# A change to a kernel

A Trainium2 kernel in raw Bass. Each change is traced through the code before it is run; then its result is given, and at the end why.

## The inputs

From the reference program:

~~~python
D_MODEL = 1024
BATCH = 1
SEQ = 512
DEPTH = 1
CHUNK = 64
MIX_WIDTH = D_MODEL
CONV_W = MIX_WIDTH // 2
LRU_W = MIX_WIDTH - CONV_W
N_CONV_HEADS = 8
N_LRU_HEADS = 8
CONV_HD = CONV_W // N_CONV_HEADS
LRU_HD = LRU_W // N_LRU_HEADS
SHORT_CONV_K = 3
LRU_CONV_K = 4
LRU_C = 8.0
N_IN = 3 * CONV_W + 2 * LRU_W
PEER_HEADS = 8
PEER_TOPK = 16
N_KEYS = 128
N_EXPERTS = N_KEYS * N_KEYS
PEER_DK = 128
PEER_DK_HALF = PEER_DK // 2
PEER_BLOCK = 128
EPS = 1e-6
MIX_WIDTH_2 = D_MODEL
MOBA_WIDTH = MIX_WIDTH_2 // 2
MOBA_HEAD_DIM = 64
MOBA_HEADS = MOBA_WIDTH // MOBA_HEAD_DIM
MOBA_BLOCK = 256
MOBA_TOPK = 3
QUERY_CHUNK = 128
GDN_WIDTH = MIX_WIDTH_2 - MOBA_WIDTH
GDN_HEAD_DIM = 128
GDN_HEADS = GDN_WIDTH // GDN_HEAD_DIM
GDN_CONV = 4
GDN_CHUNK = 64
IN_SPLITS = (MOBA_WIDTH,) * 4 + (GDN_WIDTH,) * 4 + (GDN_HEADS, GDN_HEADS)
IN_WIDTH = sum(IN_SPLITS)
RMS_EPS = 1e-6
NEG_INF = -1e30
_drawn_inputs = setup_inputs
def setup_inputs(seed=0):
    out = dict(first_inputs(seed))
    for name, value in second_inputs(seed + 1).items():
        if name != "x":
            out[name + "_2"] = value
    return out
def setup_inputs(seed=0):
    import zlib
    import numpy as np
    out = dict(_drawn_inputs(seed))
    spreads = {}
    factors = {'norm1_g': 3.989, 'b_r': 8.0, 'b_i': 8.0, 'gn_a': 7.615, 'gn_b': 7.588, 'norm2_g': 5.241}
    for name, (base, spread) in spreads.items():
        noise = np.random.default_rng([zlib.crc32(name.encode()), seed]).standard_normal(out[name].shape)
        drawn = base * np.exp(spread * noise) if base else spread * noise
        out[name] = __import__('jax').numpy.asarray(drawn.astype(out[name].dtype))
    for name, factor in factors.items():
        out[name] = (out[name] * factor).astype(out[name].dtype)
    return out
~~~

## The kernel

This version passes the check below. Parts that the changes do not touch are left out, as marked.

~~~python
from contextlib import ExitStack
import concourse.bass as bass
from concourse import mybir
P = 128
D = 1024
KC = D // P
T = 512
TB = T // P
F32 = mybir.dt.float32
F32R = mybir.dt.float32r
U32 = mybir.dt.uint32
ALU = mybir.AluOpType
# ... lines 13 to 15 left out
HEADS = 8
# ... lines 17 to 20 left out
SPLIT = 2
# ... lines 22 to 42 left out
GH = 4
LEVELS = 7
MH = 8
def second_block_steps():
    steps = []
    slots = iter(range(MH * TB + 4))
    def attend():
        i = next(slots, None)
        if i is None:
            return
        if i >= 4:
            steps.append(("pv", i - 4))
        if 3 <= i < MH * TB + 3:
            steps.append(("turn", i - 3))
        if i < MH * TB:
            steps.append(("logits", i))
        if 1 <= i <= MH * TB:
            steps.append(("probs", i - 1))
# ... lines 61 to 86 left out
    for level in range(LEVELS):
        for what, tb in (("M", 0), ("M", 1), ("X", 0), ("M", 2), ("X", 1), ("M", 3), ("X", 2), ("X", 3)):
            if what == "X":
                if fill < 32:
                    steps.append(("unit", fill))
                elif fill == 32:
                    steps += [("values", q) for q in range(TB)]
                    attend()
                elif not (level == 6 and tb % 2):
                    attend()
                fill += 1
            steps.append((what, level, tb))
            if (what, level, tb) in (("X", 5, 1), ("X", 6, 1)):
                steps.append(("tokens", level - 5))
            if what == "M" and 4 * level + tb + 2 < 4 * LEVELS:
# ... lines 102 to 117 stand in the diff
        if c:
            steps.append(("msum", c - 1))
    steps.append(("msum", KC - 1))
    return steps
STEPS2 = second_block_steps()
JOBS, READERS = {}, []
def _jobs():
    def job(name, readers=1):
        JOBS[name] = len(READERS)
        READERS.append(readers)
    for st in STEPS2:
        kind, n = st[0], st[1:]
# ... lines 130 to 142 left out
        if kind == "X":
            if n[0] < LEVELS - 1:
                job(("x", *n))
            job(("xt", *n))
        if kind == "tokens":
            job(("kt", *n), 2)
            job(("vt", *n))
        if kind == "solve":
            job(("wt", *n))
            job(("u", *n))
        if kind == "read" and n[0]:
            job(("ws", *n))
        if kind == "scan":
            job(("o", *n))
            if n[0] < TB - 1:
# ... lines 158 to 165 stand in the diff
        self.eng, self.sem, self.n, self.at = eng, sem, 0, None
    def post(self, ins):
        ins.then_inc(self.sem, 1)
        self.n += 1
        return self.n
    def wait(self):
        self.eng.wait_ge(self.sem, self.n if self.at is None else self.at + self.n)
    def link(self, ins):
        self.post(ins)
        self.wait()
def build(nc, A, out):
    with ExitStack() as ctx:
        def sb(name, shape, dt=F32):
            return ctx.enter_context(nc.sbuf_tensor(name, shape, dt))
        def sem(name):
            return ctx.enter_context(nc.semaphore(name))
        PS = ctx.enter_context(nc.psum_tensor("PS", [P, 8, 512], F32))
        xres = sb("xres", [P, KC, T])
        act_hi = sb("act_hi", [P, KC, T], F32R)
        act_lo = sb("act_lo", [P, KC, T], F32R)
# ... lines 186 to 188 left out
        ident = sb("ident", [P, P])
        ones = sb("ones", [P, P])
# ... lines 191 to 196 left out
        arena = sb("arena", [P, ARENA])
        used = {}
        def region(name, start, *shape, dt=None):
            n = 1
            for s in shape:
                n *= s
            assert start + n <= ARENA, (name, start + n)
            used[name] = (start, start + n)
            ap = arena[:, start:start + n]
            if dt is not None:
                ap = ap.bitcast(dt)
            if len(shape) == 2:
                ap = ap.rearrange("p (a b) -> p a b", a=shape[0])
            if len(shape) == 3:
                ap = ap.rearrange("p (a b c) -> p a b c", a=shape[0], b=shape[1])
            return ap
        def col(name, c=0, n=1):
            return cols[:, COLS[name] + c:COLS[name] + c + n]
        eps = small[:, 0:1]
# ... lines 216 to 234 left out
        sq = region("sq", 24600, 2, 512)
# ... lines 236 to 238 left out
        rinv = region("rinv", 27672, 1, 512)[:, 0, :]
# ... lines 240 to 246 left out
        S = region("S", 0, TB * HEADS * 2, N_KEYS)
# ... lines 248 to 269 left out
        cv = region("cv", 0, 12, T)
        th2 = region("th2", 6144, 2, T)
        AT = region("AT", 6144, TB, 512)
        IT = region("IT", 8192, TB, 512)
# ... lines 274 to 281 left out
        aq = region("aq", 18432, 4, T)
        ak = region("ak", 20480, 4, T)
        av = region("av", 22528, 4, T)
        masks = region("masks", 28184, LEVELS, P)
        ND = region("ND", 29080, 1, 512)[:, 0, :]
        state = region("state", 29592, 1, 512)[:, 0, :]
        cin = region("cin", 30104, 2, 516)
        az = region("az", 24600, 4, T)
        dz012 = region("dz012", 16896, 3, T)
        dz = [dz012[:, 0, :], dz012[:, 1, :], dz012[:, 2, :], region("dz3", 30104, 1, T)[:, 0, :]]
# ... lines 292 to 301 stand in the diff
            return small2[:, at:at + n]
        ba = cols2(0, 32)
        beta, dx, dax, dexp, dz_, dt1, dt2, dacc, rate = (cols2(32 + 16 * i, 16) for i in range(9))
        gcum = cols2(176, 48)
        egcum = cols2(224, 48)
# ... lines 307 to 313 stand in the diff
        def h4(ap):
            return ap.rearrange("p (h n) -> p h n", h=GH)
        def dram(name, shape):
            return nc.dram_tensor(name, shape, F32).ap()
        gates_d = dram("gates_d", [N_KEYS // QUAD, P, T // WT, QUAD * WT])
        gel_d = dram("gel_d", [N_KEYS // QUAD, P, QUAD, T])
# ... lines 320 to 333 left out
        sq_ready = sem("sq_ready")
        sq_used = sem("sq_used")
        sum_ready = sem("sum_ready")
        rms_ready = sem("rms_ready")
        rinv_ready = sem("rinv_ready")
        tmp_ready = sem("tmp_ready")
        ahi_ready = sem("ahi_ready")
# ... lines 341 to 380 left out
        bank_full = [sem(f"bank_full{b}") for b in range(2, 6)]
        bank_free = [sem(f"bank_free{b}") for b in range(2, 6)]
# ... lines 383 to 387 left out
        mean_ready = sem("mean_ready")
        rr_ready = sem("rr_ready")
        x1_ready = sem("x1_ready")
        z_done = sem("z_done")
# ... lines 392 to 397 stand in the diff
        cv_ready = sem("cv_ready")
        norm_ready = sem("norm_ready")
        ba_sb = sem("ba_sb")
# ... lines 401 to 416 left out
        wu_ready = sem("wu_ready")
        vn_ready = sem("vn_ready")
        o_ready = sem("o_ready")
# ... lines 420 to 432 left out
        def bank(*name):
            return 2 + JOBS[name] % 4
        def wait_full(eng, *name):
            n = JOBS[name]
            eng.wait_ge(bank_full[n % 4], n // 4 + 1)
        def wait_free(eng, *name):
            n = JOBS[name]
            if n >= 4:
                eng.wait_ge(bank_free[n % 4], sum(READERS[n % 4:n:4]))
# ... lines 442 to 445 left out
        def freed_by(name):
            n = JOBS[name]
            return sum(READERS[n % 4:n + 1:4])
        def full(ins, *name):
            ins.then_inc(bank_full[JOBS[name] % 4], 1)
        def freed(ins, *name):
            ins.then_inc(bank_free[JOBS[name] % 4], 1)
# ... lines 453 to 641 left out
        def _(pe):
            def linear(u, k, bank, r=None, split=None, order=range(KC), between=None):
                pe.wait_ge(lo_split, u + 1 if r is None else r + (u + 1))
                for i, c in enumerate(order):
                    if split is not None:
                        pe.wait_ge(alo_ready, split + i + 1)
                    for n, (w, x) in enumerate(((w_hi, act_hi), (w_lo, act_hi), (w_hi, act_lo))):
                        mm = pe.matmul(PS[:, bank, :], w[:, k % SPLIT, c * P:(c + 1) * P], x[:, c, :],
# ... lines 650 to 656 left out
            def square_sum(first, c, count, index, mat):
# ... lines 658 to 660 left out
                mm = pe.matmul(PS[:, 6 + index % 2, :], mat[:, :], sq[:, (first + c) % 2, :],
# ... lines 662 to 666 left out
            def ada_half(h):
                pe.wait_ge(ada_acc, h + 1)
                for n in range(4):
                    mm = pe.matmul(PS[:, 5, 4 * h + n:4 * h + n + 1], acc[:, h % 2, n * P:(n + 1) * P], ones[:, 0:1],
# ... lines 671 to 734 left out
            for n in range(TB * 4):
# ... lines 736 to 738 left out
                for e in range(2):
                    mm = pe.matmul(PS[:, 3 + n % 2, 256 * e:256 * e + 256], qT[:, 2 * hp + e, tb * P:(tb + 1) * P],
# ... lines 741 to 749 left out
            def gate_group(g, k, r=None, first=False):
# ... lines 751 to 754 left out
                for t in range(GROUP):
                    s = (GROUP * k + t) % ONEHOT
                    mm = pe.matmul(PS[:, 2 + k % 4, t * P:(t + 1) * P], hot_i[:, s, :], hot_j[:, s, :],
# ... lines 758 to 765 left out
            for k in range(8):
# ... lines 767 to 769 left out
                if k == 0:
                    for tb in range(TB):
# ... lines 772 to 774 left out
                        for n in range(3):
                            mm = pe.transpose(PS[:, 2, n * P:(n + 1) * P], routed_sb[tb][:, n, :], ident[:, :])
# ... lines 777 to 789 left out
            def experts(b, k, r=None, start=False, stop=False):
# ... lines 791 to 793 left out
                for c in range(KC):
                    for n, (w, x) in enumerate(((w_hi, act_hi), (w_lo, act_hi), (w_hi, act_lo))):
                        mm = pe.matmul(PS[:, c, :], w[:, k % SPLIT, c * P:(c + 1) * P], x[:, k % 2, :],
# ... lines 797 to 808 left out
            def heads(name, lhs, rhs, at=None):
                b = bank(*name)
                wait_free(pe, *name)
                for h in range(GH):
                    mm = pe.matmul(PS[:, b, h * P:(h + 1) * P], lhs(h), rhs(h), start=True, stop=True)
                full(mm, *name)
            def both_sums(i, c):
# ... lines 816 to 819 left out
                mm = pe.matmul(PS[:, 7, :], fin2[:, c, :], sq[:, i % 2, :], start=(i == 0), stop=(i == KC - 1))
# ... lines 821 to 824 left out
            def turned(name, src, n=4):
                b = bank(*name)
                wait_free(pe, *name)
                for h in range(n):
                    mm = pe.transpose(PS[:, b, h * P:(h + 1) * P], src(h), ident[:, :])
                full(mm, *name)
            for st in STEPS2:
# ... lines 832 to 846 left out
                if kind == "rates":
# ... lines 848 to 850 left out
                    for c in range(KC):
                        for i, (w, x) in enumerate(((ba_hi, act_hi), (ba_lo, act_hi), (ba_hi, act_lo))):
                            mm = pe.matmul(PS[0:8, bank("ba"), :], w[:, c, :], x[:, c, :],
                                           start=(c == 0 and i == 0), stop=(c == KC - 1 and i == 2))
                    full(mm, "ba")
                if kind == "rates_turned":
                    pe.wait_ge(ba_row, 1)
                    wait_free(pe, "bat")
                    for q in range(TB):
                        mm = pe.transpose(PS[:, bank("bat"), 8 * q:8 * q + 8], th2[0:8, 0, q * P:(q + 1) * P], ident[0:8, 0:8])
# ... lines 861 to 868 left out
                if kind == "products":
# ... lines 870 to 873 left out
                    pe.wait_ge(norm_ready, 8)
# ... lines 875 to 889 left out
                if kind == "solve":
# ... lines 891 to 893 left out
                    heads(("u", tb), lambda h: h4(DTm[:, tb, :])[:, h, :], lambda h: h4(VB[:, tb % 2, :])[:, h, :])
                if kind == "read" and tb:
                    pe.wait_ge(wu_ready, tb + 1)
                    pe.wait_ge(state_ready, tb)
                    heads(("ws", tb), lambda h: h4(Dm[:, tb, :])[:, h, :], lambda h: h4(state)[:, h, :])
                if kind == "scan":
                    if tb:
                        pe.wait_ge(vn_ready, tb)
                    else:
                        pe.wait_ge(wu_ready, 1)
                        pe.wait_ge(at_ready, TB)
                    vn = M1[:, tb % 2, :] if tb else AT[:, 0, :]
                    wait_free(pe, "o", tb)
# ... lines 907 to 914 stand in the diff
                        heads(("su", tb), lambda h: cv[:, 4 + h, t], lambda h: h4(vn)[:, h, :])
# ... lines 916 to 927 stand in the diff
                        pe.wait_ge(l_ready, n)
                    else:
                        pe.wait_ge(rms_ready, 20)
                        pe.wait_ge(p_dve, 20)
                    s64 = slice(64 * e, 64 * e + 64)
                    pe.matmul(PS[:, 6, 0:(qb + 1) * P], aq[s64, m, qb * P:(qb + 1) * P],
                              ak[s64, m, 0:(qb + 1) * P], start=True, stop=True).then_inc(s_full, 1)
                if kind == "turn":
# ... lines 936 to 938 left out
                    for kb in range(n % 4 + 1):
                        mm = pe.transpose(PS[:, 7, kb * P:(kb + 1) * P], L[:, n % 3, kb * P:(kb + 1) * P], ident[:, :])
                    mm.then_inc(pt_full, 1)
                if kind == "pv":
                    m, e, qb = n // 8, n // 4 % 2, n % 4
                    if n == 0:
                        pe.wait_ge(p_dve, 32)
                        pe.wait_ge(avt_ready, TB)
# ... lines 947 to 949 left out
                    for kb in range(qb + 1):
                        mm = pe.matmul(PS[64 * e:64 * e + 64, m % 2, qb * P:(qb + 1) * P],
                                       avt[:, kb, P * m + 64 * e:P * m + 64 * e + 64], PT[n % 2][:, kb * P:(kb + 1) * P],
# ... lines 953 to 962 stand in the diff
            chain = Chain(act, act_chain)
            def upper_part(u, k, r=None):
                at = (lambda v: v) if r is None else (lambda v: r + v)
                if r is None:
                    act.wait_ge(raw_in[k % RAW], 16 * (u // RAW + 1))
                else:
                    act.wait_ge(raw_in[k % RAW], r * (16 // RAW) + 16 * (u // RAW + 1))
# ... lines 970 to 981 stand in the diff
                               scale=1.0 / width).then_inc(rms_ready, 1)
            def operand(n, shift=None, chunk=None):
                act.wait_ge(tmp_ready, made(n))
                if shift is None:
                    act.activation(act_hi[:, n % 8 if chunk is None else chunk, :], tmp[:, n % 2, :], ACT.Copy).then_inc(ahi_ready, 1)
                else:
                    act.activation(act_hi[:, n % 8 if chunk is None else chunk, :], tmp[:, n % 2, :], ACT.Identity, bias=shift).then_inc(ahi_ready, 1)
            act.wait_ge(consts_in, 16)
            act.activation(cth, col("c", 0, 8), ACT.Tanh, scale=0.5).then_inc(c_tanh, 1)
            act.wait_ge(x_in, 16)
            for c in range(8):
                square(c, xres[:, c, :])
# ... lines 994 to 1000 left out
            act.activation(ba_hi[:, :, :].rearrange("p c n -> p (c n)"), ba_w[:, :], ACT.Copy).then_inc(ba_hi_r, 1)
            act.wait_ge(lam_neg, 1)
            act.activation(sp[1], sp[0], ACT.Exp, scale=-1.0).then_inc(lam_exp, 1)
            for u in range(U_OUT):
# ... lines 1005 to 1007 left out
                if kind == "xr":
                    act.activation(xrp[:, m, 3:515], PS[:, u % 3, :], ACT.Copy).then_inc(z_act, 1)
                if kind == "gr":
                    act.activation(gg[:, m, :], PS[:, u % 3, :], ACT.Gelu).then_inc(z_act, 1)
                if kind == "xa":
                    if m >= 2:
                        act.wait_ge(z_dve, 2 * (m - 2) + 1)
                    act.activation(xa[:, m % 2, :], PS[:, u % 3, :], ACT.Copy).then_inc(z_act, 1)
                if GATES + 1 <= u < GATES + 5:
# ... lines 1017 to 1019 left out
                    act.activation(tr[:, g, :], PS[:, r_bank, :], ACT.Tanh, bias=hbr[:, g:g + 1], scale=0.5).then_inc(gates_th, 1)
                    act.activation(ti[:, g, :], PS[:, i_bank, :], ACT.Tanh, bias=hbi[:, g:g + 1], scale=0.5).then_inc(gates_th, 1)
                if GATES + 2 <= u < GATES + 6:
# ... lines 1023 to 1026 left out
                    act.activation(tr[:, g, :], tr[:, g, :], ACT.Tanh, bias=dec[:, g:g + 1],
                                   scale=dec[:, g:g + 1]).then_inc(s_ready, 1)
# ... lines 1029 to 1035 left out
                if u == GATES + 7:
                    for g in range(4):
                        act.wait_ge(s_used, g + 1)
                        act.activation(tr[:, g, :], tr[:, g, :], ACT.Sqrt, scale=-1.0).then_inc(root_ready, 1)
            def y_upper(i):
                act.wait_ge(y_scaled, i + 1)
                act.activation(act_hi[:, Y_ORDER[i], :], y[:, Y_ORDER[i], :], ACT.Copy).then_inc(ahi_ready, 1)
# ... lines 1043 to 1100 left out
            def gate_copy(g, k, b, r=None):
# ... lines 1102 to 1104 left out
                act.activation(stage_w[:, b, :].rearrange("p (j t) -> p j t", t=WT)[:, :, t0:t0 + GROUP],
                               PS[:, 2 + k % 4, :].rearrange("p (t j) -> p j t", t=GROUP), ACT.Copy).then_inc(gate_sb, 1)
            def eight(r=None):
                for k in range(8):
# ... lines 1109 to 1120 left out
                    if k % 4 == 3:
                        n = 8 * (b + 1) + (0 if r is None else 16)
                        act.wait_ge(gate_sb, n if r is None else r * 16 + n)
# ... lines 1124 to 1129 left out
            act.wait_ge(routed_ready, TB)
# ... lines 1131 to 1144 left out
            for i, c in enumerate(X_ORDER):
                act.wait_ge(x_ready, 8 + i + 1)
                act.activation(act_hi[:, c, :], xres[:, c, :], ACT.Copy, scale=fgain[:, c:c + 1]).then_inc(ahi_ready, 1)
# ... lines 1148 to 1151 left out
            act.activation(rms[:, 1, :], tmp[:, 1, :], ACT.Sqrt, bias=eps).then_inc(rms_ready, 1)
            upper_part(U_IN2 + 3, 3)
            def copy(dst, name, sem_=None, scale=1.0):
                wait_full(act, *name)
                act.activation(dst, PS[:, bank(*name), :], ACT.Copy, scale=scale).then_inc(sem_, 1)
            for st in STEPS2:
                kind, n, tb = st[0], st[1], st[-1]
                t = slice(tb * P, (tb + 1) * P)
                if kind == "unit":
# ... lines 1161 to 1163 left out
                    if 24 <= n < 32:
                        if n >= 26:
                            act.wait_ge(z_done, n - 25)
                        act.wait_ge(p_dve, n + 1)
                        src = az[:, n - 24, :] if n < 28 else dz[n - 28]
                        act.activation(tmp[:, n % 2, :], src, ACT.Tanh, scale=0.5).then_inc(z_th, 1)
# ... lines 1170 to 1176 stand in the diff
                        act.wait_ge(cv_ready, n - 1)
                    act.activation(th2[:, n % 2, :], cv[:, n, :], ACT.Tanh).then_inc(th_ready, 1)
                if kind == "square":
                    act.wait_ge(cv_ready, n + 1)
                    square(32 + n, cv[:, n, :])
                if kind == "sum":
                    root(12 + n, 1)
                if kind == "rates_turned":
                    act.wait_ge(ba_sb, 1)
                    b3 = ba.rearrange("p (q n) -> p q n", n=8)
                    act.activation(beta.rearrange("p (q n) -> p q n", n=4), b3[:, :, 0:4], ACT.Tanh, scale=0.5).then_inc(rate_out, 1)
                    act.activation(ealog, col("alog", 0, 4), ACT.Exp).then_inc(rate_out, 1)
                    act.wait_ge(rate_in, 1)
                    act.activation(dexp, dax, ACT.Exp, scale=-1.0).then_inc(rate_out, 1)
# ... lines 1191 to 1208 left out
                if kind == "tokens":
                    wait_full(act, "kt", tb)
                    act.wait_ge(tok_dve, tb + 1)
                    for h in range(GH):
                        ins = act.activation(cv[:, 4 + h, t], PS[:, bank("kt", tb), h * P:(h + 1) * P], ACT.Copy,
                                             scale=egcum[:, 32 + 4 * tb + h:33 + 4 * tb + h])
                        ins.then_inc(kd_chain, 1)
                    act.wait_ge(kd_chain, 4 * (tb + 1))
                    freed(act.nop(), "kt", tb)
                    act.nop().then_inc(tok_act, 1)
                if kind == "solve":
                    wait_full(act, "wt", tb)
                    freed(act.activation(Dm[:, tb, :], PS[:, bank("wt", tb), :], ACT.Copy), "wt", tb)
                    wait_full(act, "u", tb)
                    act.activation(AT[:, tb, :], PS[:, bank("u", tb), :], ACT.Copy).then_inc(wu_ready, 1)
                    act.wait_ge(wu_ready, tb + 1)
# ... lines 1225 to 1231 stand in the diff
                    wait_full(act, "av", tb)
                    if tb == 0:
                        act.wait_ge(lo_split, U_OUT2)
                    act.activation(avt[:, tb, :], PS[:, bank("av", tb), :], ACT.Copy).then_inc(avt_ready, 1)
# ... lines 1236 to 1252 stand in the diff
                    act.activation(L[:, n % 3, 0:w], L[:, n % 3, 0:w], ACT.Exp, bias=nmax[:, n:n + 1],
                                   accum_out=psum_[:, n:n + 1]).then_inc(e_ready, 1)
                if kind == "turn":
                    w = (n % 4 + 1) * P
                    act.wait_ge(pt_full, n + 1)
                    if n >= 2:
                        act.wait_ge(pv_done, n - 1)
# ... lines 1260 to 1271 stand in the diff
            v = nc.vector
            def log1p(z, x, t1, t2, acc):
                chain.link(v.tensor_scalar(t1, x, 2.0, None, ALU.add))
                chain.link(v.reciprocal(t2, t1))
# ... lines 1276 to 1283 left out
            def invert(index, read=0, by=None):
                dve.wait_ge(rms_ready, index + 1)
                if read:
                    dve.wait_ge(by or tmp_ready, read)
                v.reciprocal(rinv, rms[:, index % 2, :]).then_inc(rinv_ready, 1)
                dve.wait_ge(rinv_ready, index + 1)
# ... lines 1290 to 1292 left out
            def rest(n, shift=None, chunk=None):
                dve.wait_ge(tmp_ready, made(n))
                dve.wait_ge(ahi_ready, n + 1)
# ... lines 1296 to 1310 left out
            def weighted(h):
                if h >= 2:
                    dve.wait_ge(ada_done, h - 1)
                for c in range(KC):
# ... lines 1315 to 1320 left out
                    else:
                        ins = v.scalar_tensor_tensor(out=acc[:, h % 2, :], in0=w, scalar=cs[:, c:c + 1], in1=acc[:, h % 2, :],
                                                     op0=ALU.mult, op1=ALU.add)
                    chain.link(ins)
                    if c % 4 == 3:
                        dve.nop().then_inc(ada_used, 1)
                dve.nop().then_inc(ada_acc, 1)
# ... lines 1328 to 1354 left out
            for m in range(4):
# ... lines 1356 to 1362 left out
                for k in range(1, 4):
                    ins = v.scalar_tensor_tensor(out=xc[:, m, :], in0=xrp[:, m, k:k + 512], scalar=w[k],
# ... lines 1365 to 1394 left out
            for u in range(8, U_OUT):
                kind, m = z_of(u)
                if kind == "gc":
# ... lines 1398 to 1400 left out
                    ins = v.tensor_tensor(pc[:, m % 2, 2:514], PS[:, u % 3, :], xa[:, m % 2, :], ALU.mult)
# ... lines 1402 to 1505 left out
            for tb in range(TB):
                own = slice(HEADS * tb, HEADS * tb + HEADS)
                v.tensor_tensor(routed_sb[tb][:, 2, :].rearrange("p (h k) -> p h k", h=HEADS), bestv[:, own, :],
                                zs[:, 1, own].unsqueeze(2).to_broadcast([P, HEADS, TOPK]), ALU.mult).then_inc(routed_ready, 1)
            def hot(g, r=None, rt=None, first=False):
                if not first:
                    dve.wait_ge(gate_ps, g - 3 if r is None else r + (g - 3))
# ... lines 1513 to 1520 left out
            dve.wait_ge(route_sb, TB)
# ... lines 1522 to 1526 left out
            def weigh(b, q, kq, r=None, first=False):
# ... lines 1528 to 1536 left out
                v.tensor_copy(act_hi[:, k, :], craw[:, k, :]).then_inc(chi_ready, 1)
# ... lines 1538 to 1540 left out
            dve.wait_ge(gate_ps, T // GROUP)
# ... lines 1542 to 1556 left out
            chain.wait()
            dve.nop().then_inc(fg_ready, 1)
            dve.wait_ge(fg_ready, 1)
            dve.wait_ge(unit_done, U_IN2)
            for i in range(9):
# ... lines 1562 to 1565 left out
                if i:
                    c = X_ORDER[i - 1]
                    dve.wait_ge(x_ready, 8 + i)
                    dve.wait_ge(ahi_ready, 24 + i)
                    v.scalar_tensor_tensor(out=act_lo[:, c, :], in0=xres[:, c, :], scalar=fgain[:, c:c + 1],
# ... lines 1571 to 1576 stand in the diff
            v.scalar_tensor_tensor(out=tmp[:, 0, :], in0=PS[:, 7, :], scalar=1.0 / D, in1=rinv, op0=ALU.mult,
                                   op1=ALU.mult).then_inc(mean_ready, 1)
            dve.wait_ge(mean_ready, 1)
            v.tensor_tensor(tmp[:, 1, :], tmp[:, 0, :], rinv, ALU.mult).then_inc(mean_ready, 1)
            dve.wait_ge(rms_ready, 12)
            v.reciprocal(rr, rms[:, 1, :]).then_inc(rinv_ready, 1)
            dve.wait_ge(rinv_ready, 12)
            v.tensor_tensor(rr, rr, rinv, ALU.mult).then_inc(rr_ready, 1)
            dve.wait_ge(rr_ready, 1)
            def per_head(dst, name, scalars, at, ops=(ALU.mult,), second=None, last=None):
                wait_full(dve, *name)
                for h in range(GH):
# ... lines 1589 to 1592 left out
            for st in STEPS2:
                kind, n, tb = st[0], st[1], st[-1]
                t = slice(tb * P, (tb + 1) * P)
                if kind == "conv":
# ... lines 1597 to 1603 left out
                    if n < 12:
# ... lines 1605 to 1607 left out
                        for k in range(1, 4):
                            ins = v.scalar_tensor_tensor(out=cv[:, n, :], in0=cin[:, n % 2, k:k + 512], scalar=w[k],
# ... lines 1610 to 1614 left out
                    if n >= 1:
                        dve.wait_ge(th_ready, n)
                        v.scalar_tensor_tensor(out=cv[:, n - 1, :], in0=th2[:, (n - 1) % 2, :], scalar=1.0,
                                               in1=cv[:, n - 1, :], op0=ALU.add, op1=ALU.mult).then_inc(cv_ready, 1)
# ... lines 1619 to 1636 left out
                if kind == "rates":
                    wait_full(dve, "ba")
                    dve.wait_ge(cv_ready, 12)
                    v.tensor_tensor(th2[0:8, 0, :], PS[0:8, bank("ba"), :], rr[0:8, :], ALU.mult).then_inc(ba_row, 1)
# ... lines 1641 to 1677 left out
                if kind == "rows":
# ... lines 1679 to 1686 left out
                    chain.wait()
                    dve.nop().then_inc(rows_in, 1)
                    dve.nop().then_inc(d_ready, 1)
                if kind == "decay":
                    per_head(AO[:, 0, :], ("gcr", tb), ngc, 4 * tb, (ALU.add, ALU.min), 0.0)
                    chain.wait()
                    freed(dve.nop(), "gcr", tb)
                    dve.nop().then_inc(dl_ready, 1)
# ... lines 1695 to 1706 left out
                    dve.nop().then_inc(at_ready, 1)
                if kind == "X":
# ... lines 1709 to 1714 left out
                    chain.wait()
# ... lines 1716 to 1718 left out
                    dve.nop().then_inc(d_ready, 1)
                if kind == "tokens":
# ... lines 1721 to 1726 left out
                    chain.wait()
                    freed(dve.nop(), "kt", tb)
                    freed(dve.nop(), "vt", tb)
                    dve.nop().then_inc(tok_dve, 1)
                if kind == "read" and tb:
                    wait_full(dve, "ws", tb)
                    v.tensor_tensor(M1[:, tb % 2, :], AT[:, tb, :], PS[:, bank("ws", tb), :], ALU.subtract).then_inc(vn_ready, 1)
                    dve.wait_ge(vn_ready, tb)
                    freed(dve.nop(), "ws", tb)
                if kind == "scan":
                    if tb < TB - 1:
# ... lines 1738 to 1740 left out
                        if tb == 0:
                            chain.link(v.tensor_copy(state, PS[:, bank("su", tb), :]))
                        else:
                            for h in range(GH):
                                s_ = h4(state)[:, h, :]
                                k = 16 + 4 * tb + h
                                chain.post(v.scalar_tensor_tensor(out=s_, in0=s_, scalar=egcum[:, k:k + 1],
                                                                  in1=PS[:, bank("su", tb), h * P:(h + 1) * P],
                                                                  op0=ALU.mult, op1=ALU.add))
# ... lines 1750 to 1774 stand in the diff
                    w = (qb + 1) * P
                    dve.wait_ge(s_full, n + 1)
                    if n == 0:
                        dve.wait_ge(avt_ready, TB)
# ... lines 1779 to 1790 left out
                if kind == "pv" and n % 8 == 7:
# ... lines 1792 to 1797 left out
                    v.scalar_tensor_tensor(out=tmp[:, m % 2, :], in0=PS[:, m % 2, :], scalar=0.5, in1=az[:, m, :],
                                           op0=ALU.mult, op1=ALU.mult).then_inc(tmp_ready, 1)
                    dve.wait_ge(tmp_ready, made(32 + m))
                    dve.nop().then_inc(om_ready, 1)
# ... lines 1802 to 1808 stand in the diff
                v.scalar_tensor_tensor(out=xres[:, c, :], in0=xres[:, c, :], scalar=col("fin", c), in1=mx[:, c, :],
                                       op0=ALU.mult, op1=ALU.add).then_inc(out_ready, 1)
def units(w, order=None):
    import numpy as np
    n = w.shape[1] // P
    u = w.reshape(KC, P, n, P).transpose(2, 1, 0, 3).reshape(n, P, D)
    return np.ascontiguousarray(u if order is None else u[order])
# ... lines 1816 to 1852 left out
~~~

## The check

Each version is built for the chip and then run in the instruction-level simulator with its race detector on. The run must end, and the outputs must be finite and agree with the reference within bounds. A version can fail by a data race, a semaphore race, a deadlock, NaN or inf, wrong values, a read of memory that it has not written, or a refusal by the build. The simulator fills memory that was never written with NaN and refuses most reads of bytes that still belong to an earlier tile.

## Change 1, to the kernel above

~~~diff
--- before.py
+++ after.py
@@ -102,16 +102,16 @@
                 steps.append(("mask", level + (tb + 2) // 4, (tb + 2) % 4))
     for kind, n in (("solve", 0), ("tokens", 2), ("solve", 1), ("read", 0), ("scan", 0), ("tokens", 3), ("solve", 2), ("read", 1), ("scan", 1), ("solve", 3), ("read", 2), ("scan", 2), ("read", 3), ("scan", 3)):
         steps.append((kind, n))
+        if kind == "scan":
+            steps.append(("gsquare", n))
+            if n >= 2:
+                steps.append(("groot", n - 2))
         if kind in ("tokens", "read", "scan"):
             attend()
-    for h in range(GH):
-        steps += [("gsquare", h), ("gsum", h)]
-        if h:
-            steps.append(("gout", h - 1))
-        attend()
+    steps.append(("gturn", 0))
     while len([st for st in steps if st[0] == "pv"]) < MH * TB:
         attend()
-    steps.append(("gout", GH - 1))
+    steps.append(("gout", 0))
     assert next(slots, None) is None, "the attention is not over"
     for c in range(KC):
         steps.append(("unit", 32 + c))
@@ -158,8 +158,9 @@
                 job(("su", *n))
         if kind == "values":
             job(("av", *n))
-        if kind == "gsum":
-            job(("gs", *n))
+        if kind == "gturn":
+            for h in range(GH):
+                job(("gt", h))
 _jobs()
 class Chain:
     def __init__(self, eng, sem):
@@ -292,10 +293,11 @@
         L = region("L", 22528, 3, 512)
         PT = [region("PT0", 24064, 1, 512)[:, 0, :], region("PT1", 30616, 1, 512)[:, 0, :]]
         rr = region("rr", 29592, 1, 512)[:, 0, :]
-        sqb = region("sqb", 12288, 2, 512)
-        rmsb = region("rmsb", 13312, 2, 512)
+        gres = region("gres", 12288, GH, T)
+        otok = region("otok", 4096, TB, 512)
+        gscratch = region("gscratch", 10240, 4, P)
         mx = region("mx", 0, KC, T)
-        small2 = sb("small2", [P, 464])
+        small2 = sb("small2", [P, 496])
         ba_hi = sb("ba_hi", [P, KC, 8], F32R)
         ba_lo = sb("ba_lo", [P, KC, 8], F32R)
         def cols2(at, n):
@@ -307,7 +309,10 @@
         ngc = cols2(272, 16)
         bge = cols2(288, 16)
         ealog = cols2(304, 4)
+        hgdn = cols2(308, 1)
         nmax = cols2(320, 32)
+        gsum = cols2(464, 16)
+        grms = cols2(480, 16)
         psum_ = cols2(352, 32)
         prec = cols2(384, 32)
         hc2w = cols2(416, 48)
@@ -392,6 +397,9 @@
         s_full = sem("s_full")
         pt_full = sem("pt_full")
         gn_done = sem("gn_done")
+        gsq_ready = sem("gsq_ready")
+        g_root = sem("g_root")
+        g_scaled = sem("g_scaled")
         p_dve = sem("p_dve")
         conv_done = sem("conv_done")
         th_ready = sem("th_ready")
@@ -907,8 +915,8 @@
                     for h in range(GH):
                         o = PS[:, bank("o", tb), h * P:(h + 1) * P]
                         if tb:
-                            pe.matmul(o, h4(state)[:, h, :], cv[:, h, t], start=True, stop=False)
-                        mm = pe.matmul(o, h4(vn)[:, h, :], h4(IT[:, tb, :])[:, h, :], start=(tb == 0), stop=True)
+                            pe.matmul(o, cv[:, h, t], h4(state)[:, h, :], start=True, stop=False)
+                        mm = pe.matmul(o, h4(IT[:, tb, :])[:, h, :], h4(vn)[:, h, :], start=(tb == 0), stop=True)
                     full(mm, "o", tb)
                     if tb < TB - 1:
                         pe.wait_ge(tok_act, tb + 1)
@@ -916,12 +924,13 @@
                 if kind == "values":
                     pe.wait_ge(p_dve, 24)
                     turned(("av", tb), lambda m: av[:, m, t])
-                if kind == "gsum":
-                    wait_free(pe, "gs", n)
-                    pe.wait_ge(sq_ready, 40 + n + 1)
-                    pe.matmul(PS[:, bank("gs", n), :], ones[:, :], sqb[:, n % 2, :], start=True, stop=True).then_inc(sq_used, 1)
-                    pe.wait_ge(sq_used, 40 + n + 1)
-                    full(pe.nop(), "gs", n)
+                if kind == "gturn":
+                    for h in range(GH):
+                        wait_free(pe, "gt", h)
+                        for q in range(TB):
+                            pe.wait_ge(g_scaled, 4 * q + h + 1)
+                            mm = pe.transpose(PS[:, bank("gt", h), q * P:(q + 1) * P], h4(otok[:, q, :])[:, h, :], ident[:, :])
+                        full(mm, "gt", h)
                 if kind == "logits":
                     m, e, qb = n // 8, n // 4 % 2, n % 4
                     if n:
@@ -953,10 +962,10 @@
                                        start=(kb == 0), stop=(kb == qb))
                     mm.then_inc(pv_done, 1)
                 if kind == "msum":
-                    pe.wait_ge(sq_ready, 44 + n + 1)
+                    pe.wait_ge(sq_ready, 40 + n + 1)
                     pe.matmul(PS[:, 6, :], ones[:, :], sq[:, n % 2, :], start=(n == 0), stop=(n == KC - 1)).then_inc(sq_used, 1)
                     if n == KC - 1:
-                        pe.wait_ge(sq_used, 44 + KC)
+                        pe.wait_ge(sq_used, 40 + KC)
                         pe.nop().then_inc(sum_ready, 1)
         @block.scalar
         def _(act):
@@ -970,12 +979,12 @@
                 if r is not None or u >= SPLIT:
                     act.wait_ge(unit_done, at(u - SPLIT + 1))
                 act.activation(w_hi[:, k % SPLIT, :], raw[:, k % RAW, :], ACT.Copy).then_inc(hi_split, 1)
-            def square(n, src, scale=1.0, buf=None):
+            def square(n, src):
                 if n >= 2:
                     act.wait_ge(sq_used, n - 1)
-                act.activation((sq if buf is None else buf)[:, n % 2, :], src, ACT.Square, scale=scale).then_inc(sq_ready, 1)
-            def root(index, width, count=None):
-                act.wait_ge(sum_ready, count or index + 1)
+                act.activation(sq[:, n % 2, :], src, ACT.Square).then_inc(sq_ready, 1)
+            def root(index, width):
+                act.wait_ge(sum_ready, index + 1)
                 if index >= 2:
                     act.wait_ge(rinv_ready, index - 1)
                 act.activation(rms[:, index % 2, :], PS[:, 6 + index % 2, :], ACT.Sqrt, bias=eps,
@@ -1170,7 +1179,7 @@
                     if n >= 32:
                         act.activation(mx[:, n - 32, :], PS[:, n % 2, :], ACT.Copy).then_inc(mx_ready, 1)
                         act.wait_ge(mx_ready, n - 31)
-                        square(44 + n - 32, mx[:, n - 32, :])
+                        square(40 + n - 32, mx[:, n - 32, :])
                 if kind == "tanh":
                     act.wait_ge(conv_done, n + 1)
                     if n >= 2:
@@ -1225,7 +1234,7 @@
                     freed(act.nop(), "u", tb)
                 if kind == "scan":
                     wait_full(act, "o", tb)
-                    act.activation(cv[:, 8:12, t], h4(PS[:, bank("o", tb), :]), ACT.Copy).then_inc(o_ready, 1)
+                    act.activation(otok[:, tb, :], PS[:, bank("o", tb), :], ACT.Copy).then_inc(o_ready, 1)
                     act.wait_ge(o_ready, tb + 1)
                     freed(act.nop(), "o", tb)
                 if kind == "values":
@@ -1236,17 +1245,17 @@
                     act.wait_ge(avt_ready, tb + 1)
                     freed(act.nop(), "av", tb)
                 if kind == "gsquare":
-                    act.wait_ge(o_ready, TB)
                     if n == 0:
-                        act.wait_ge(wu_ready, TB)
-                    square(40 + n, cv[:, 8 + n, :], buf=sqb)
-                if kind == "gsum":
-                    wait_full(act, "gs", n)
-                    if n >= 2:
-                        act.wait_ge(rinv_ready, 20 + n - 1)
-                    freed(act.activation(rmsb[:, n % 2, :], PS[:, bank("gs", n), :], ACT.Sqrt, bias=eps, scale=1.0 / P), "gs", n)
-                    act.wait_ge(bank_free[JOBS[("gs", n)] % 4], freed_by(("gs", n)))
-                    act.nop().then_inc(rms_ready, 1)
+                        act.wait_ge(bank_full[JOBS[("o", 0)] % 4], JOBS[("o", 0)] // 4 + 1)
+                    for h in range(GH):
+                        if n:
+                            act.wait_ge(gsq_ready, 4 * (n - 1) + h + 1)
+                        act.activation(gscratch[:, h, :], h4(otok[:, n, :])[:, h, :], ACT.Square,
+                                       accum_out=gsum[:, 4 * n + h:4 * n + h + 1]).then_inc(gsq_ready, 1)
+                if kind == "groot":
+                    own = slice(0, 12) if n == 0 else slice(12, 16)
+                    act.wait_ge(gsq_ready, own.stop)
+                    act.activation(grms[:, own], gsum[:, own], ACT.Sqrt, bias=eps, scale=1.0 / P).then_inc(g_root, 1)
                 if kind == "logits":
                     act.wait_ge(nm_ready, n + 1)
                     w = (n % 4 + 1) * P
@@ -1260,12 +1269,12 @@
                     act.activation(PT[n % 2][:, 0:w], PS[:, 7, 0:w], ACT.Copy).then_inc(pt_ready, 1)
                 if kind == "pv" and n % 8 == 7:
                     operand(32 + n // 8, chunk=n // 8)
-                if kind == "gout" and n == GH - 1:
+                if kind == "gout":
                     act.wait_ge(pv_done, MH * TB)
                     for h in range(GH):
                         act.wait_ge(gn_done, h + 1)
-                        act.activation(act_hi[:, 4 + h, :], cv[:, 8 + h, :], ACT.Copy).then_inc(ahi_ready, 1)
-            root(24, D, 21)
+                        act.activation(act_hi[:, 4 + h, :], gres[:, h, :], ACT.Copy).then_inc(ahi_ready, 1)
+            root(20, D)
         @block.vector
         def _(dve):
             chain = Chain(dve, dve_chain)
@@ -1571,6 +1580,7 @@
                                            in1=act_hi[:, c, :].bitcast(F32), op0=ALU.mult,
                                            op1=ALU.subtract).then_inc(alo_ready, 1)
             v.memset(cin[:, :, 0:4], 0.0).then_inc(pads_ready, 1)
+            chain.post(v.tensor_scalar(hgdn, col("gdn"), 0.5, None, ALU.mult))
             chain.link(v.tensor_scalar(hc2w, col("c2w", 0, 48), 0.5, None, ALU.mult))
             dve.wait_ge(sum_ready, 12)
             invert(10, 16)
@@ -1750,25 +1760,27 @@
                             chain.wait()
                         freed(dve.nop(), "su", tb)
                         dve.nop().then_inc(state_ready, 1)
+                if kind == "groot":
+                    own = slice(0, 12) if n == 0 else slice(12, 16)
+                    dve.wait_ge(g_root, n + 1)
+                    chain.link(v.reciprocal(gsum[:, own], grms[:, own]))
+                    for k in range(own.start, own.stop):
+                        o = h4(otok[:, k // 4, :])[:, k % 4, :]
+                        v.tensor_scalar(o, o, gsum[:, k:k + 1], None, ALU.mult).then_inc(g_scaled, 1)
+                if kind == "gturn":
+                    dve.wait_ge(wu_ready, TB)
+                    for h in range(GH):
+                        wait_full(dve, "gt", h)
+                        v.scalar_tensor_tensor(out=gres[:, h, :], in0=PS[:, bank("gt", h), :], scalar=hgdn, in1=dz[h],
+                                               op0=ALU.mult, op1=ALU.mult).then_inc(gn_done, 1)
+                    dve.wait_ge(gn_done, GH)
+                    for h in range(GH):
+                        freed(dve.nop(), "gt", h)
                 if kind == "gout":
-                    dve.wait_ge(rms_ready, 20 + n + 1)
-                    if n:
-                        dve.wait_ge(gn_done, n)
-                        chain.wait()
-                    else:
-                        dve.wait_ge(norm_ready, 8)
-                    v.reciprocal(rinv, rmsb[:, n % 2, :]).then_inc(rinv_ready, 1)
-                    dve.wait_ge(rinv_ready, 20 + n + 1)
-                    chain.link(v.scalar_tensor_tensor(out=cv[:, 8 + n, :], in0=cv[:, 8 + n, :], scalar=col("gdn"),
-                                                      in1=rinv, op0=ALU.mult, op1=ALU.mult))
-                    v.scalar_tensor_tensor(out=cv[:, 8 + n, :], in0=cv[:, 8 + n, :], scalar=0.5, in1=dz[n],
-                                           op0=ALU.mult, op1=ALU.mult).then_inc(gn_done, 1)
-                if kind == "gout" and n == GH - 1:
-                    dve.wait_ge(gn_done, GH)
                     dve.wait_ge(pv_done, MH * TB)
                     for h in range(GH):
                         dve.wait_ge(ahi_ready, 36 + h + 1)
-                        v.tensor_tensor(act_lo[:, 4 + h, :], cv[:, 8 + h, :], act_hi[:, 4 + h, :].bitcast(F32),
+                        v.tensor_tensor(act_lo[:, 4 + h, :], gres[:, h, :], act_hi[:, 4 + h, :].bitcast(F32),
                                         ALU.subtract).then_inc(alo_ready, 1)
                 if kind == "logits":
                     m, e, qb = n // 8, n // 4 % 2, n % 4
@@ -1802,7 +1814,7 @@
                     rest(32 + m, chunk=m)
             dve.wait_ge(x1_ready, 8)
             dve.wait_ge(gn_done, GH)
-            invert(24)
+            invert(20)
             for c in range(8):
                 chain.link(v.scalar_tensor_tensor(out=mx[:, c, :], in0=mx[:, c, :], scalar=col("post2", c), in1=rinv,
                                                   op0=ALU.mult, op1=ALU.mult))
~~~

### Trace

1. The diff, hunk by hunk.
 - Steps: each scan n is followed by ("gsquare", n), and n = 2, 3 also by ("groot", n-2). The tail becomes one gturn and one gout.
 - Jobs: four ("gt", h) replace the four ("gs", n).
 - Regions: gres 12288..14336 (where sqb and rmsb were), otok 4096..6144, gscratch 10240..10752. small2 grows to 496 columns, with hgdn, gsum, grms.
 - Semaphores gsq_ready, g_root, g_scaled.
 - PE: the "o" product swaps operands; gturn transposes; msum offset 44 becomes 40.
 - ACT: square and root simplified; scan writes otok; gsquare and groot added; gout reads gres; root(20).
 - DVE: hgdn; groot scaling; gturn product; gout; invert(20).

2. Steps and the "o" product. The passing form wrote lhsT = state (dk x dv), rhs = q (dk x tokens), giving dv x tokens. The new `pe.matmul(o, cv[:, h, t], h4(state)[:, h, :], ...)` gives tokens x dv, and the IT/vn pair swaps the same way. The Trainium skill (TensorE) states lhsT.T @ rhs, so both terms are tokens x dv in the same bank slice. start and stop flags are unchanged. This closes.

3. Small columns. ealog is 304..308, hgdn 308..309, nmax from 320; hc2w is 416..464, gsum 464..480, grms 480..496. No overlap, and the tensor has 496 columns. hgdn is posted just before a `chain.link`, whose wait covers both increments.

4. ACT gsquare. For n = 0, h = 0..3 write gscratch[h] and gsum columns 0..3, gsq_ready reaching 4. For n = 1, head h waits for h+1; for n = 3, 8+h+1. So the reuse of gscratch[h] is ordered. The otok[n] read follows `act.wait_ge(o_ready, tb + 1)` in the scan step just before. groot 0 waits 12 and takes columns 0..12; groot 1 waits 16 and takes 12..16. These close. gscratch's former owner at 10240 is in left-out lines, so it stays undecided.

5. DVE groot. g_root 1 then 2; the reciprocal is linked before its scalar use. g_scaled reaches 12, then 16, and k = 4q+h makes PE's `4 * q + h + 1` exact. The in-place scaling follows ACT's squares through g_root. Closed.

6. gturn. Four consecutive jobs take four different banks. PE fills all four; DVE waits each, writes gres, waits gn_done 4, then frees. No job follows that needs those frees. Transposing otok[q] head h into columns q*128 gives dv x 512 tokens, the layout dz[h] has. gres waits for `wu_ready` TB, the same wait the old squares into that area had. Closed.

7. Counters. sq_ready: four old increments (41..44) are gone, and square(40+n) with msum 40+n+1 matches. sum_ready stays 21 for root(20); `rinv_ready` needs 19 there; the four gs increments of rms_ready and rinv_ready are gone, so invert(20) expects 21. These agree.

8. otok's bytes. `cv = region("cv", 0, 12, T)` places chunk c at 512c, so otok[tb] is exactly cv[:, 8+tb, :], all 512 columns. The old scan wrote `cv[:, 8:12, t]`, only the 128 tokens of block tb. The new scan 0 writes the whole of chunk 8. Who still needs chunk 8 then?

9. What chunks 8..11 hold. Conv units n < 12 fill cv; the scan uses cv[:, h, t] as the query and cv[:, 4+h, t] as the key tokens; norm_ready 8 covers the eight query and key chunks. That leaves chunks 8..11 as values, and ("vt", tb) turns the values of block tb. The PE's tokens line falls in lines 875 to 889, left out; its source is inferred from cv being the only printed home of the twelve conv outputs, and from the old code writing block tb of chunks 8..11 only after tokens tb. Under that reading, vt tb reads cv[:, 8+h, 128tb:128tb+128] for h = 0..3.

10. Order of the steps: `... ("tokens", 2), ("solve", 1), ("read", 0), ("scan", 0), ("tokens", 3), ...`. tokens 3 comes after scan 0. So head 0 of vt 3 reads chunk 8 columns 384..511, which are otok[0] columns 384..511: the output of head 3 for block 0. If ACT's copy lands first, U for block 3 is built from wrong data. tokens 0, 1 and 2 stand ahead of scan 0. Later scans write chunks 9..11 after tokens 3 in the list.

11. Does any wait order ACT's write of otok[0] against PE's vt 3? Number the jobs from kt2 = a: vt2 = a+1, wt1 = a+2, u1 = a+3, o0 = a+4, su0 = a+5, kt3 = a+6, vt3 = a+7. kt3 needs wt1's bank free, vt3 needs u1's. ACT frees both at solve 1, before scan 0. Neither waits for the freeing of o0, which follows the otok copy.
 The attend between scan 0 and tokens 3 has PE work whose ACT inputs come from earlier attends: pv i-4 uses the PT copy of the previous attend, turn i-3 uses older probabilities. The PT copy, and the Exp behind those probabilities, were issued by ACT before scan 0's copy. The su0 product waits `tok_act` 1, older still. The one PE-to-ACT edge is bank_full of o0, and it precedes vt 3. In the other direction, ACT's scan 0 waits for nothing that follows vt 3.

12. So the write of otok[0] and the read of cv[:, 8, 384:512] are on different engines with no semaphore between them in either direction, as far as the printed lines go. The big-picture page of the Trainium skill says engines run in parallel and only semaphores order them, and calls unsynced access to the same memory a hazard. The values may also come out wrong, yet the access pair is unordered on every schedule.

13. ACT gout reads gres after gn_done h+1, and DVE's act_lo residual reads the same gres after ahi_ready 36+h+1. Closed; no fault there.

14. Weighing. The new layout, counters and bank frees hold up. The fault is the aliasing of otok[0] with value chunk 8 while tokens 3 is still due, and nothing orders the two engines. Wrong values follow when the copy lands first, but the detector would meet the unordered pair either way. The residual doubt is the left-out vt source line and any left-out wait beside it. The forecast is a data race, with wrong values as the second possibility.

Verdict before the run: it fails with a data race (chance of passing: 9 in 100).

### Result

The version failed with a data race.

~~~text
RaceCondition: Single-core race (core 0)
READ(arena) without proper synchronization with prior op WRITE(arena) which is Activation instruction #944, but this READ is only synchronized with Activation instructions through #942.
Prior Instruction I-6848 : ACT Activation wait:S[bank_full3]>=29 out=[dt.float32@arena_set+4096:[[31136, 128], [1, 512]]] in=[dt.float32@PS_set+1536:[[4096, 128], [1, 512]], 0, 1, 0] func=ActivationFunctionType.Copy  update:S[o_ready]++1
Current Instruction I-4902 :  PE Matmult wait:S[bank_free2]>=29 out=[dt.float32@PS_set+1024:[[4096, 128], [1, 128]]] in=[dt.float32@ident_set:[[128, 128], [1, 128]], dt.float32@arena_set+4480:[[31136, 128], [1, 128]]] start_tensor_calc=True stop_tensor_calc=True is_transpose=True tile_size=(128, 128) tile_position=(0, 0) 
~~~

## Trying a fix

Steps 8 to 12 found this fault. ACT's write at arena 4096, 512 wide, is `otok[0]`, all of `cv` chunk 8; PE's transpose from arena 4480 reads columns 384..511 of that chunk for block 3. A repair must keep each block's output inside its own columns.

~~~diff
--- before.py
+++ after.py
@@ -295,5 +295,6 @@
         rr = region("rr", 29592, 1, 512)[:, 0, :]
         gres = region("gres", 12288, GH, T)
-        otok = region("otok", 4096, TB, 512)
+        def otok(q, h):
+            return cv[:, 8 + h, q * P:(q + 1) * P]
         gscratch = region("gscratch", 10240, 4, P)
         mx = region("mx", 0, KC, T)
@@ -930,5 +931,5 @@
                         for q in range(TB):
                             pe.wait_ge(g_scaled, 4 * q + h + 1)
-                            mm = pe.transpose(PS[:, bank("gt", h), q * P:(q + 1) * P], h4(otok[:, q, :])[:, h, :], ident[:, :])
+                            mm = pe.transpose(PS[:, bank("gt", h), q * P:(q + 1) * P], otok(q, h), ident[:, :])
                         full(mm, "gt", h)
                 if kind == "logits":
@@ -1235,5 +1236,5 @@
                 if kind == "scan":
                     wait_full(act, "o", tb)
-                    act.activation(otok[:, tb, :], PS[:, bank("o", tb), :], ACT.Copy).then_inc(o_ready, 1)
+                    act.activation(cv[:, 8:12, t], h4(PS[:, bank("o", tb), :]), ACT.Copy).then_inc(o_ready, 1)
                     act.wait_ge(o_ready, tb + 1)
                     freed(act.nop(), "o", tb)
@@ -1251,5 +1252,5 @@
                         if n:
                             act.wait_ge(gsq_ready, 4 * (n - 1) + h + 1)
-                        act.activation(gscratch[:, h, :], h4(otok[:, n, :])[:, h, :], ACT.Square,
+                        act.activation(gscratch[:, h, :], otok(n, h), ACT.Square,
                                        accum_out=gsum[:, 4 * n + h:4 * n + h + 1]).then_inc(gsq_ready, 1)
                 if kind == "groot":
@@ -1766,5 +1767,5 @@
                     chain.link(v.reciprocal(gsum[:, own], grms[:, own]))
                     for k in range(own.start, own.stop):
-                        o = h4(otok[:, k // 4, :])[:, k % 4, :]
+                        o = otok(k // 4, k % 4)
                         v.tensor_scalar(o, o, gsum[:, k:k + 1], None, ALU.mult).then_inc(g_scaled, 1)
                 if kind == "gturn":
~~~

Block tb again overwrites only the 128 columns of chunks 8..11 that its own value transposes have read, as in the passing kernel. Squares, scaling and `gturn` address the same slices, so the token-major layout and every semaphore count remain. The first race may hide another: `gscratch` at 10240..10752 lies over a region whose definition is left out, and `gsquare` writes it before the later solves. Its placement looks deliberate, so a pass is likely. Chance of passing: 80 in 100.

The patched version passed the check.

The run confirms that the race is gone and that the rewritten `otok` reads agree with the reference; the patched version was not run on a chip. The patch cures the fault with no wait added. It gives up the contiguous row per block, while the token-major product, the batched roots and the final turn stay. The forecast's remark on `gscratch` rests on left-out lines; the check raised no objection to its place. The sentence before the patch that a repair must keep each block's output inside its own columns is too strict: bytes that nothing else still needs, or a deadlock-free ordering of the copy after `vt` 3's read, would also remove this race.

## Why change 1 failed

Engines are ordered only by semaphores, and unsynced access to the same memory is a real hazard, as the Trainium skill's big-picture page states. Before the change, scan tb wrote only block tb's columns, after a wait for a product that PE issues behind that block's own value transposes. A chip would be harmed whenever the copy lands first, because head 0's values of block 3 would be head 3's output of block 0 (not run).

The trace in hindsight. The forecast was right. Steps 8 to 12 decided it and hold: they name the same bytes and the same two engines as the message. Step 11's job numbering fits: `bank_full3` at 29 makes o0 job 113 in bank 3, hence `vt` 3 job 116 in bank 2 and u1 job 112 its predecessor there.

Step 9 inferred the `vt` source from left-out lines, and the message's read at arena+4480 agrees with it. Step 14 left open a wait beside it; "only synchronized with Activation instructions through #942" closes that.

To carry over. When a change turns a per-block slice of a shared buffer into a whole-row layout over the same bytes, list which later steps still read the other blocks' columns and check that each of those reads is ordered ahead of the new write, across engines by a semaphore or a chain of waits.
